# A change to a kernel

A Trainium2 kernel in raw Bass. Each change is traced through the code before it is run; then its result is given, and at the end why.

## The inputs

From the reference program:

~~~python
D_MODEL = 1024
BATCH = 1
SEQ = 256
DEPTH = 2
HEAD_DIM = 64
ATTN_WIDTH = D_MODEL // 2
N_Q_HEADS = ATTN_WIDTH // HEAD_DIM
N_KV_HEADS = 2
GQA_GROUP = N_Q_HEADS // N_KV_HEADS
KV_WIDTH = N_KV_HEADS * HEAD_DIM
WINDOW = 128
BLOCK = 128
N_BUCKETS = 32
MAX_DISTANCE = 128
SSM_GROUP_CH = 16
SSM_WIDTH = D_MODEL // 2
SSM_GROUPS = SSM_WIDTH // SSM_GROUP_CH
SSM_STATE = 64
DT_MIN = 1e-3
DT_MAX = 1e-1
N_BRANCHES = 2
IN_COLS = ATTN_WIDTH + 2 * KV_WIDTH + SSM_WIDTH + N_BRANCHES * D_MODEL
D_FF = 2816
N_EXPERTS = 8
TOP_K = 2
D_FF_EXPERT = 3584
N_DENSE = (DEPTH + 1) // 2
N_MOE = DEPTH // 2
PLE_DIM = 256
DEEPNORM_ALPHA = (2 * DEPTH) ** 0.25
DEEPNORM_BETA = (8 * DEPTH) ** -0.25
LN_EPS = 1e-5
NEG_INF = -1e30
kernel_name = "hybrid_swa_s5_moe_deepnorm"
~~~

The reference program's inputs, by name, type and shape:

~~~text
x: float32 [1, 256, 1024]
p: float32 [2, 1, 256, 256]
rel_bias: float32 [32, 8]
w_in: float32 [2, 1024, 3328]
attn_sinks: float32 [2, 8]
ssm_lambda_re: float32 [2, 32, 64]
ssm_lambda_im: float32 [2, 32, 64]
ssm_log_dt: float32 [2, 32]
ssm_b_re: float32 [2, 32, 64, 16]
ssm_b_im: float32 [2, 32, 64, 16]
ssm_c_re: float32 [2, 32, 16, 64]
ssm_c_im: float32 [2, 32, 16, 64]
ssm_d: float32 [2, 512]
w_glu: float32 [2, 512, 512]
b_glu: float32 [2, 512]
w_branch_attn: float32 [2, 512, 1024]
w_branch_ssm: float32 [2, 512, 1024]
w_out: float32 [2, 1024, 1024]
ln1_g: float32 [2, 1024]
ln1_b: float32 [2, 1024]
ffn_w_gate_up: float32 [1, 1024, 5632]
ffn_w_down: float32 [1, 2816, 1024]
moe_router: float32 [1, 1024, 8]
moe_w_gate_up: float32 [1, 8, 1024, 7168]
moe_w_down: float32 [1, 8, 3584, 1024]
ple_w_proj: float32 [2, 256, 1024]
ple_w_gate: float32 [2, 1024, 1024]
ln2_g: float32 [2, 1024]
ln2_b: float32 [2, 1024]
~~~

## The kernel

This version passes the check below. Parts that the changes do not touch are left out, as marked.

~~~python
from contextlib import ExitStack
import numpy as np
import concourse.bass as bass
from concourse import mybir
F32 = mybir.dt.float32
F32R = mybir.dt.float32r
I32 = mybir.dt.int32
U32 = mybir.dt.uint32
ALU = mybir.AluOpType
ACT = mybir.ActivationFunctionType
AX = mybir.AxisListType.X
P = 128
D = 1024
SEQ = 256
DEPTH = 2
KD = D // P
NB = SEQ // P
HEADS, HD, BUCKETS = 8, 64, 32
AW = 512
KA = AW // P
SG, SCH, SST = 32, 16, 64
ST = SG * SST // P
# ... lines 23 to 60 left out
def program(nc, x, xT_in, pT_in, relb, hot_in, const_in, sinks, lre_in, lim_in, ldt_in, b_in, c_in,
# ... lines 62 to 64 left out
    with ctx:
# ... lines 66 to 81 left out
        small = place("small", [P, 40, 32])
# ... lines 83 to 90 left out
        bias = place("bias", [P, HEADS, SEQ])
        phase = place("phase", [P, 2, 2, 4, SEQ])
        bmat = place("bmat", [P, DEPTH, 2, 4, P])
        cmat = place("cmat", [P, 2, DEPTH * ST, 32])
        ptm = place("ptm", [P, 2, 512])
# ... lines 96 to 134 left out
        def cut(n, *dims, reset=None):
            if reset is not None:
# ... lines 137 to 145 left out
        qT = cut(4 * SEQ, 4)
# ... lines 147 to 150 left out
        lg = cut(4 * SEQ, 4)
        pr = cut(8 * P, 8)
# ... lines 153 to 163 stand in the diff
        assert at[0] <= ARENA
        craw = cut(2 * DEPTH * ST * 32, 2, reset=0)
        relb_sb = cut(HEADS * P, HEADS)
        hot_sb = cut(BIAS_W)
        rows = arena[:, PROBS_AT:PROBS_AT + HEADS * BIAS_W].rearrange("p (h m) -> p h m", h=HEADS)
        def sm(i, n=32, j=0):
            return small[:, i, j:j + n]
        (LRE, LIM, LDT, DT, RR, TH, K1, K2, SN, SH, CS, NR, NI, DEN, CRE, CIM) = range(16)
        PWR, PWI = 16, 24
        sm_d, sm_hb = sm(32, 8), sm(33, 8)
# ... lines 174 to 180 stand in the diff
        selm = small[:, 39, 0:16].rearrange("p (a b) -> p a b", a=2)
        oh = small[:, 33, 8:24].rearrange("p (a b) -> p a b", a=2)
        topf = small[:, 32, 8:24].rearrange("p (a b) -> p a b", a=2)
        gts = sm(35, 6, 20)
        cnt = sm(36, 2, 12)
        psum = ctx.enter_context(nc.psum_tensor("psum", [P, 8, 512], F32))
        bank = [psum[:, i, :] for i in range(8)]
# ... lines 188 to 197 left out
        prep_in, const_dma, x_dma, bias_dma = sem("prep_landed"), sem("const_landed"), sem("x_landed"), sem("bias_moved")
        angle_dma, table_dma, xT_dma = sem("state_parameters_landed"), sem("bias_tables_landed"), sem("transposed_input_landed")
        powers_ready, bias_banks = sem("powers_ready"), (7, 6, 5, 4)
        bias_ps, bias_row, bias_out = sem("bias_row_ready"), sem("bias_row_copied"), sem("bias_row_stored")
# ... lines 202 to 204 left out
        params_ready, phase_ready, phase_used = sem("params_ready"), sem("phase_ready"), sem("phase_used")
# ... lines 206 to 208 left out
        rot_ready, rot_used, xs_ready, y_full, y_free = (sem("rotated_back"), sem("rotated_back_used"), sem("states_ready"),
                                                         sem("y_full"), sem("y_free"))
# ... lines 211 to 214 left out
        soft_in, soft_exp, probs = sem("logits_ready"), sem("exp_ready"), sem("probs_ready")
# ... lines 216 to 227 left out
        def arrived(eng, u):
            eng.wait_ge(landed[u % RING], 16 * (u // RING + 1))
# ... lines 230 to 241 left out
        def make_hi(eng, u, laps=0):
            n = split_index(u)
            eng.wait_ge(landed[u % RING], 16 * (u // RING + 1) + laps * 16)
            if n >= SPLIT:
                eng.wait_ge(halves_used, n - SPLIT + 1 + laps * RING)
            eng.activation(wh[:, u % SPLIT, :], ring[:, u % RING, :], ACT.Copy).then_inc(hi_ready, 1)
        def make_lo(eng, u, laps=0):
            eng.wait_ge(hi_ready, split_index(u) + 1 + laps * RING)
            eng.tensor_tensor(wl[:, u % SPLIT, :], ring[:, u % RING, :], wh[:, u % SPLIT, :].bitcast(F32),
                              ALU.subtract).then_inc(lo_ready, 1)
        class Chain:
            def __init__(self, eng, s):
                self.eng, self.sem, self.n, self.base = eng, s, 0, 0
            def link(self, ins):
# ... lines 256 to 261 stand in the diff
            def krows(w, k, n=2):
# ... lines 263 to 270 stand in the diff
            yield krows(w_pp[l], 0)
            yield from (krows(w_pg[l], k) for k in range(0, KD, 2))
        @block.sync
        def _(sp):
            for row, src in ((LDT, ldt_in), (LIM, lim_in), (LRE, lre_in)):
                sp.dma_start(small[:, row, :], src).then_inc(angle_dma, 16)
# ... lines 277 to 290 left out
            def small_loads():
                for dst, src in ((bmat[:].rearrange("p a b c d -> p (a b c d)"), b_in), (craw.rearrange("p a b -> p (a b)"), c_in),
                                 (sm_d, d_in), (sm_hb, bglu_in), (sink, sinks)):
                    sp.dma_start(dst, src).then_inc(prep_in, 16)
                sp.dma_start(cst[:], const_in[:, :]).then_inc(const_dma, 16)
            def skew_bias():
                sp.wait_ge(bias_row, HEADS)
# ... lines 298 to 300 left out
                sp.dma_start(bias[:], flat.rearrange("h (q m) -> q h m", m=BIAS_W - 1)[:, :, 0:SEQ]).then_inc(bias_dma, 16)
# ... lines 302 to 339 left out
            sp.wait_ge(unit_used, DEPTH * PLAIN_UNITS)
# ... lines 341 to 367 left out
        def _(pe):
# ... lines 369 to 386 left out
            def bias_rows(turn):
                if turn == 0:
                    pe.wait_ge(table_dma, 32)
                for n, b in enumerate(bias_banks):
                    h = 4 * turn + n
                    if turn:
                        pe.wait_ge(bias_row, h - 3)
# ... lines 394 to 396 left out
            for l in range(DEPTH):
                U, G = l * (DENSE_UNITS + FFN_UNITS), l * GEMM_GROUPS
                state = {"u": U, "g": G}
                if l:
                    pe.wait_ge(xT_ready, 4)
                def project(kind):
                    u, g = state["u"], state["g"]
                    w = slot(u, KD)
                    arrived(pe, u)
                    b = open_group(g)
                    for t in range(2):
                        for q, m in ((0, HD), (HD, HD)) if kind == "kv" else ((0, P),):
                            for k in range(KD):
                                mm = pe.matmul(b[q:q + m, t * SEQ:(t + 1) * SEQ], w[:, k, t * m:(t + 1) * m], xT[:, k, :],
                                               start=(k == 0), stop=(k == KD - 1))
                    mm.then_inc(g_full, 1)
                    state["g"] += 1
                    if kind == "kv":
                        b = open_group(g + 1)
                        for t in range(NB):
                            for k in range(KD):
                                mm = pe.matmul(b[:, t * P:(t + 1) * P], xT[:, k, t * P:(t + 1) * P], w[:, k, P:2 * P],
                                               start=(k == 0), stop=(k == KD - 1))
                        mm.then_inc(g_full, 1)
                        state["g"] += 1
                    pe.drain().then_inc(unit_used, 1)
                    state["u"] += 1
                def input_states(b):
                    if b == 0:
                        pe.wait_ge(u_ready, 2 * (l + 1))
                        pe.wait_ge(prep_in, 80)
                    if 8 * l + b >= 1:
                        pe.wait_ge(bu_free, 8 * l + b)
                    for t in range(2):
                        i = 2 * b + t
                        q, c = 32 * (i % 4), i // 4
                        for ri in range(2):
                            mm = pe.matmul(bank[2 + t][:, ri * SEQ:(ri + 1) * SEQ], bmat[q:q + 32, l, ri, c, :],
                                           uT[q:q + 32, c, :], start=True, stop=True)
                    mm.then_inc(bu_full, 1)
                def output_states(b):
# ... lines 438 to 443 stand in the diff
                    for t in range(2):
                        i = 2 * b + t
                        q = 32 * (i % 4)
                        for ri in range(2):
                            mm = pe.matmul(bank[4][q:q + 32, 0:SEQ], cmat[:, ri, l * ST + i, :],
                                           xs[:, ri, t * SEQ:(t + 1) * SEQ], start=(ri == 0), stop=(ri == 1))
                    mm.then_inc(y_full, 1)
                def scores(i):
# ... lines 452 to 458 stand in the diff
                    for j in range(4):
                        h = 4 * kv + j
                        q = HD * (h % 2)
                        mm = pe.matmul(halves(5 + j % 2)[:, j // 2, SEQ - keys:SEQ], qT[q:q + HD, h // 2, n * P:(n + 1) * P],
                                       kT[q:q + HD, kv, 0:keys], start=True, stop=True)
                    mm.then_inc(sc_full, 1)
                def transpose_probs(i):
                    n = i // 2
                    if i == 0:
                        pe.wait_ge(const_dma, 16)
                    pe.wait_ge(probs, 4 * l + i + 1)
                    for j in range(4):
                        for s in range(1 - n, 2):
                            mm = pe.transpose(bank[5 + j // 2][:, (2 * (j % 2) + s) * P:(2 * (j % 2) + s + 1) * P],
                                              lg[:, j, s * P:(s + 1) * P], ident)
                    mm.then_inc(pt_full, 1)
                def attend(i):
                    n, kv = i // 2, i % 2
                    pe.wait_ge(pt_ready, 4 * l + i + 1)
                    if 4 * l + i >= 1:
                        pe.wait_ge(a_ready, 4 * l + i)
                    for j in range(4):
                        blocks = range(1 - n, 2)
                        for s in blocks:
                            mm = pe.matmul(bank[7][HD * (j % 2):HD * (j % 2) + HD, (j // 2) * P:(j // 2 + 1) * P],
                                           vt[:, s - 1 + n, kv * HD:(kv + 1) * HD], pr[:, 2 * j + s, :],
                                           start=(s == blocks[0]), stop=(s == 1))
                    mm.then_inc(av_full, 1)
                project("u")
                if l == 0:
                    bias_rows(0)
                project("u")
# ... lines 491 to 518 stand in the diff
                w = slot(u, KA)
                for m in range(4):
                    if m % 2 == 0:
                        b = open_group(g + m // 2)
                    for k in range(KA):
                        mm = pe.matmul(b[:, (m % 2) * SEQ:(m % 2 + 1) * SEQ], w[:, k, m * P:(m + 1) * P], ga[:, k, :],
                                       start=(k == 0), stop=(k == KA - 1))
# ... lines 526 to 532 stand in the diff
                    arrived(pe, u + i)
                for c in range(KD):
                    b = open_group(g + c)
                    for s, act in ((0, aT), (1, sT)):
# ... lines 537 to 669 left out
            def project(j, o, u, it):
                for kk in (0, 4):
                    pe.wait_ge(lo_ready, split_index(u) + 1 + it * EXPERT_UNITS)
                    for k in range(4):
                        mm = product(bank[HIDDEN_BANKS[j % 2][o]], xgh[:, kk + k, :], xgl[:, kk + k, :], u, 4, k, 0, 512,
                                     kk + k == 0, kk + k == KD - 1)
                    if o and kk:
                        mm.then_inc(h_full, 1)
                        pe.drain().then_inc(halves_used, 1)
                    else:
                        mm.then_inc(halves_used, 1)
                    u += 1
# ... lines 682 to 741 left out
            project(0, 0, order_first[("g", 0)], 0)
            project(0, 1, order_first[("u", 0)], 0)
            project(1, 0, order_first[("g", 1)], 0)
# ... lines 745 to 750 left out
        def _(act):
            act.wait_ge(exp_in, 1)
            act.activation(sm(SN), sm(TH), ACT.Sin).then_inc(exp_out, 1)
            act.activation(sm(SH), sm(TH), ACT.Sin, scale=0.5).then_inc(exp_out, 1)
            def copy_rows(turn):
                for n, b in enumerate(bias_banks):
                    h = 4 * turn + n
                    act.wait_ge(bias_ps, h + 1)
                    act.activation(rows[:, h, :], bank[b][:, 0:BIAS_W], ACT.Copy).then_inc(bias_row, 1)
            for l in range(DEPTH):
                G = l * GEMM_GROUPS
                gate = [0]
                def group(g):
# ... lines 764 to 776 stand in the diff
                        act.wait_ge(av_full, 4 * l + i)
                    n = i // 2
                    for j in range(2):
                        src = bank[5 + j][:, :].rearrange("p (h s n) -> p h s n", h=2, s=2)
                        dst = pr[:, 4 * j:4 * j + 4, :].rearrange("p (h s) n -> p h s n", h=2)
                        ins = act.activation(dst[:, :, 1 - n:, :], src[:, :, 1 - n:, :], ACT.Copy)
                    ins.then_inc(pt_ready, 1)
                def copy_attended(i):
                    n, kv = i // 2, i % 2
                    act.wait_ge(av_full, 4 * l + i + 1)
                    src = bank[7][:, 0:2 * P].rearrange("p (c n) -> p c n", c=2)
                    act.activation(aT[:, 2 * kv:2 * kv + 2, n * P:(n + 1) * P], src, ACT.Copy).then_inc(a_ready, 1)
# ... lines 789 to 794 left out
                for g in (2, 3):
                    src = group(g)
                    act.activation(qT[:, 2 * (g - 2):2 * (g - 1), :], src, ACT.Copy, scale=HD ** -0.5).then_inc(qk_ready, 1)
# ... lines 798 to 801 left out
                act.nop().then_inc(g_free[0], 1)
                act.wait_ge(g_full, G + 6)
# ... lines 804 to 816 stand in the diff
                    ins.then_inc(glu_th, 1)
# ... lines 818 to 823 stand in the diff
                        act.wait_ge(g_full, g + 1)
                        b, q = i // 2, i % 2
                        src = bank[g % 2][:, :].rearrange("p (k n) -> p k n", k=4)
                        act.activation(dst[:, 4 * q:4 * q + 4, b * P:(b + 1) * P], src, ACT.Copy).then_inc(done, 1)
                        if done is xT_ready:
                            act.wait_ge(done, n0 + i + 1)
                            act.nop().then_inc(g_free[g % 2], 1)
                U = l * (DENSE_UNITS + FFN_UNITS) + PLAIN_UNITS
# ... lines 832 to 840 left out
                if l == 1:
                    act.wait_ge(soft_in, 2 * 4 * DEPTH + 1)
                    act.activation(gts[:, 0:2], gts[:, 0:2], ACT.Exp).then_inc(soft_exp, 1)
# ... lines 844 to 849 left out
                for o, b in enumerate(OUT_BANKS):
                    ins = act.activation(pth[:, o, :], bank[b][:, :], ACT.Tanh, scale=0.5)
                ins.then_inc(pg_th, 1)
# ... lines 853 to 946 left out
        def _(pool):
# ... lines 948 to 951 left out
                    pool.wait_ge(ln_used, 2 * n)
                pool.dma_start(lnp[:], ln_in[n]).then_inc(ln_dma, 16)
# ... lines 954 to 1000 stand in the diff
                    pool.dma_start(pT[:], pT_in[1].rearrange("(k p) n -> p k n", p=P)).then_inc(pt_dma, 16)
                else:
# ... lines 1003 to 1007 left out
        def _(dve):
            c = Chain(dve, dve_step)
            link = c.link
            def exp_accurate(dst, src, t1, t2, t3):
                link(dve.tensor_scalar(t1, src, -87.0, 88.0, ALU.max, ALU.min))
                link(dve.tensor_scalar(t2, t1, 1.4426950408889634, 12582912.0, ALU.mult, ALU.add))
                link(dve.tensor_scalar(t2, t2, -12582912.0, None, ALU.add))
                link(dve.scalar_tensor_tensor(out=t1, in0=t2, scalar=-0.693359375, in1=t1, op0=ALU.mult, op1=ALU.add))
                link(dve.scalar_tensor_tensor(out=t1, in0=t2, scalar=2.12194440e-4, in1=t1, op0=ALU.mult, op1=ALU.add))
                link(dve.tensor_scalar(t3, t1, 1 / 5040.0, 1 / 720.0, ALU.mult, ALU.add))
                for co in (1 / 120.0, 1 / 24.0, 1 / 6.0, 0.5, 1.0, 1.0):
                    link(dve.tensor_tensor(t3, t3, t1, ALU.mult))
                    link(dve.tensor_scalar(t3, t3, co, None, ALU.add))
                link(dve.tensor_scalar(t2, t2, 127.0, 8388608.0, ALU.add, ALU.mult))
                link(dve.tensor_copy(t1.bitcast(I32), t2))
                link(dve.tensor_tensor(dst, t3, t1, ALU.mult))
            dve.wait_ge(angle_dma, 48)
            exp_accurate(sm(DT), sm(LDT), sm(NR), sm(NI), sm(DEN))
            link(dve.tensor_tensor(sm(TH), sm(LIM), sm(DT), ALU.mult))
            link(dve.tensor_scalar(sm(K1), sm(TH), 0.15915494309189535, 12582912.0, ALU.mult, ALU.add))
            link(dve.tensor_scalar(sm(K1), sm(K1), -12582912.0, None, ALU.add))
            for part in (6.28125, 1.9340515136718750e-3, 1.2556659146e-06):
                link(dve.scalar_tensor_tensor(out=sm(TH), in0=sm(K1), scalar=-part, in1=sm(TH), op0=ALU.mult, op1=ALU.add))
            dve.tensor_scalar(sm(TH), sm(TH), -3.1415925, 3.1415925, ALU.max, ALU.min).then_inc(exp_in, 1)
            dve.wait_ge(exp_out, 2)
            link(dve.tensor_tensor(sm(CS), sm(SH), sm(SH), ALU.mult))
            link(dve.tensor_scalar(sm(CS), sm(CS), -2.0, 1.0, ALU.mult, ALU.add))
            dve.tensor_copy(sm(PWR), sm(CS))
            link(dve.tensor_copy(sm(PWI), sm(SN)))
            for j in range(7):
                a, b = sm(PWR + j), sm(PWI + j)
                dve.tensor_tensor(sm(K1), a, a, ALU.mult)
                dve.tensor_tensor(sm(K2), b, b, ALU.mult)
                link(dve.tensor_tensor(sm(PWI + j + 1), a, b, ALU.mult))
# ... lines 1042 to 1077 stand in the diff
                        link(dve.bn_stats(stat[:, h, :], src[:, b, h * 512:(h + 1) * 512]))
                    link(dve.bn_aggr(mv, stat))
                    dve.tensor_scalar(veps, mv[:, 1:2], EPS, None, ALU.add).then_inc(var_ready, 1)
                    dve.wait_ge(rstd_ready, NB * n + b + 1)
                    link(dve.tensor_scalar(dst[:, b, :], src[:, b, :], mv[:, 0:1], rstd, ALU.subtract, ALU.mult))
# ... lines 1083 to 1088 left out
            def route():
# ... lines 1090 to 1095 left out
                dve.tensor_tensor(gts[:, 0:2], top[:, :, 1], top[:, :, 0], ALU.subtract).then_inc(soft_in, 1)
                dve.wait_ge(soft_exp, 8 * DEPTH + 1)
                link(dve.tensor_scalar(gts[:, 2:4], gts[:, 0:2], 1.0, None, ALU.add))
                link(dve.reciprocal(gts[:, 2:4], gts[:, 2:4]))
# ... lines 1100 to 1109 left out
            def assign_slots():
# ... lines 1111 to 1115 left out
                link(dve.tensor_reduce(cnt[:, 0:1], bank[2][:, 16:24], AX, ALU.max))
                link(dve.tensor_scalar(cnt[:, 0:1], cnt[:, 0:1], float(P), float(NE), ALU.is_gt, ALU.mult))
                link(dve.tensor_scalar(cnt[:, 0:1], cnt[:, 0:1], float(NE - 1), None, ALU.add))
                dve.nop().then_inc(routed, 1)
                dve.tensor_copy(npass[0:1, 0:1], cnt[0:1, 0:1]).then_inc(pass_ready, 1)
                dve.wait_ge(pass_ready, 1)
# ... lines 1122 to 1132 stand in the diff
                    dve.wait_ge(bu_full, n + 1)
                    re, im = psum[:, 2:4, 0:SEQ], psum[:, 2:4, SEQ:2 * SEQ]
                    p4 = prod.rearrange("p a (t n) -> p a t n", t=2)
                    c4, s4 = phase[:, pn % 2, 0, t0:t0 + 2, :], phase[:, pn % 2, 1, t0:t0 + 2, :]
                    dve.tensor_tensor(p4[:, 0], re, c4, ALU.mult)
                    dve.tensor_tensor(p4[:, 1], im, s4, ALU.mult)
                    dve.tensor_tensor(p4[:, 2], im, c4, ALU.mult)
                    dve.tensor_tensor(p4[:, 3], re, s4, ALU.mult).then_inc(bu_free, 1)
                    dve.wait_ge(bu_free, n + 1)
                    dve.tensor_tensor(vw[:, 0, :], prod[:, 0, :], prod[:, 1, :], ALU.add)
                    link(dve.tensor_tensor(vw[:, 1, :], prod[:, 2, :], prod[:, 3, :], ALU.subtract))
                    for t in range(2):
                        i = l * ST + 2 * b + t
                        for ri in range(2):
# ... lines 1147 to 1152 stand in the diff
                    dve.tensor_tensor(rot[:, 1, :], vw[:, 3, :], si, ALU.mult)
                    dve.tensor_tensor(rot[:, 2, :], vw[:, 2, :], si, ALU.mult)
# ... lines 1155 to 1160 stand in the diff
                    dve.wait_ge(sc_full, 4 * l + i + 1)
                    if l == 0 and i == 0:
                        dve.wait_ge(bias_dma, 16)
                    if 4 * l + i >= 1:
                        dve.wait_ge(pt_full, 4 * l + i)
                    for j in range(2):
                        h = 4 * kv + j
                        ins = dve.tensor_tensor(lg[:, j:4:2, o:], halves(5 + j)[:, :, o:], bias[:, h:h + 3:2, o:], ALU.add)
                    link(ins)
                    link(dve.tensor_reduce(mx, lg[:, :, o:], AX, ALU.max))
# ... lines 1171 to 1182 stand in the diff
                                      ALU.mult).then_inc(probs, 1)
                def skip_term(ch):
                    dve.wait_ge(y_full, 8 * l + 2 * ch + 2)
# ... lines 1186 to 1195 stand in the diff
                dve.wait_ge(gelu_th, l + 1)
                link(dve.scalar_tensor_tensor(out=ga, in0=ga, scalar=1.0, in1=yT, op0=ALU.add, op1=ALU.mult))
# ... lines 1198 to 1203 stand in the diff
                    g = 16 + k
                    dve.wait_ge(g_full, G + g + 1)
# ... lines 1206 to 1217 left out
                for o, b in enumerate(OUT_BANKS):
                    part = xa[:, o // 2, (o % 2) * 512:(o % 2 + 1) * 512]
                    link(dve.scalar_tensor_tensor(out=part, in0=bank[b][:, :], scalar=0.5, in1=part, op0=ALU.mult, op1=ALU.add))
                U = l * (DENSE_UNITS + FFN_UNITS) + PLAIN_UNITS
                dve.wait_ge(pT_hi, l + 1)
                dve.tensor_tensor(pTl[:], pT[:], pTh[:].bitcast(F32), ALU.subtract).then_inc(pT_lo, 1)
                make_lo(dve, U)
                layer_norm(2 * l, xa, xb)
                if l == 1:
                    dve.wait_ge(rt_hi, 1)
                    dve.tensor_tensor(rtl[:], rt, rth[:].bitcast(F32), ALU.subtract).then_inc(rt_lo, 1)
                for i in range(4):
# ... lines 1230 to 1232 left out
                    part = (slice(None), slice(4 * q, 4 * q + 4), slice(b * P, (b + 1) * P))
                    dve.tensor_tensor(xTl[part], bank[g % 2][:, :].rearrange("p (k n) -> p k n", k=4), xTh[part].bitcast(F32),
                                      ALU.subtract).then_inc(xT_lo, 1)
# ... lines 1236 to 1247 left out
                for o, b in enumerate((0, 1, 4, 7)):
                    part = xa[:, o // 2, (o % 2) * 512:(o % 2 + 1) * 512]
                    link(dve.scalar_tensor_tensor(out=ptmp[:], in0=pth[:, o, :], scalar=1.0, in1=bank[b][:, :], op0=ALU.add, op1=ALU.mult))
                    link(dve.scalar_tensor_tensor(out=part, in0=ptmp[:], scalar=0.5, in1=part, op0=ALU.mult, op1=ALU.add))
                if l == 1:
# ... lines 1253 to 1255 left out
                    for b in range(NB):
                        dve.tensor_scalar(pick[:, b, :], iota, posm[:, b, 0:1], None, ALU.is_equal)
                        ins = dve.tensor_scalar(pickw[:, b, :], iota, posm[:, b, 0:1], comb[:, b, 0:1], ALU.is_equal, ALU.mult)
                    ins.then_inc(pick_ready, 1)
# ... lines 1260 to 1266 left out
                def hidden_lo(i, par):
                    dve.wait_ge(hid_hi, i)
                    dve.tensor_tensor(hidl[:, par, :], hff[:], hidh[:, par, :].bitcast(F32), ALU.subtract).then_inc(h_ready, 1)
                    dve.wait_ge(h_ready, i)
                if l == 0:
# ... lines 1272 to 1289 left out
                    for o, b in enumerate(OUT_BANKS):
                        part = xa[:, o // 2, (o % 2) * 512:(o % 2 + 1) * 512]
# ... lines 1292 to 1296 left out
            def picks(n):
                for b in range(NB):
                    slot = posm[:, b, bass.ds(n, 1)]
                    dve.tensor_scalar(pick[:, b, :], iota, slot, None, ALU.is_equal)
                    ins = dve.tensor_scalar(pickw[:, b, :], iota, slot, comb[:, b, bass.ds(n, 1)], ALU.is_equal, ALU.mult)
                ins.then_inc(pick_ready, 1)
            def gathered_lo(x0, n, it):
                for half in range(2):
                    dve.wait_ge(xg_ready, n + half + 1)
                    x = x0 + half
                    dve.tensor_tensor(xgl[:, 4 * half:4 * half + 4, :], bank[5 + x % 2][:, :].rearrange("p (a b) -> p a b", a=4),
                                      xgh[:, 4 * half:4 * half + 4, :].bitcast(F32), ALU.subtract).then_inc(xg_lo, 1)
# ... lines 1309 to 1316 left out
            def hidden_lo(i, x, it):
                dve.wait_ge(hT_ready, it * ESTEPS + i + 1)
                dve.tensor_tensor(hidl[:, i % 2, :], bank[5 + x % 2][:, :], hidh[:, i % 2, :].bitcast(F32),
                                  ALU.subtract).then_inc(hT_lo, 1)
                dve.wait_ge(hT_lo, it * ESTEPS + i + 1)
                dve.nop().then_inc(x_free[x % 2], 1)
            def expert(it, last):
# ... lines 1324 to 1346 left out
                for o in range(2):
                    g = x + 1 + o
                    dve.wait_ge(x_full, it * SLOT_GROUPS + g + 1 + EARLY)
                    part = xa[:, 0, o * 512:(o + 1) * 512]
                    link(dve.tensor_tensor(part, bank[5 + g % 2][:, :], part, ALU.add))
                    dve.nop().then_inc(x_free[g % 2], 1)
                for o in range(2):
                    dve.wait_ge(spread_full, 2 * it + o + 1)
                    part = xa[:, 1, o * 512:(o + 1) * 512]
                    dve.tensor_tensor(part, bank[2 + o][:, :], part, ALU.add).then_inc(outer_added, 1)
# ... lines 1357 to 1420 left out
~~~

## The check

Each version is built for the chip and then run in the instruction-level simulator with its race detector on. The run must end, and the outputs must be finite and agree with the reference within bounds. A version can fail by a data race, a semaphore race, a deadlock, NaN or inf, wrong values, a read of memory that it has not written, or a refusal by the build. The simulator fills memory that was never written with NaN and refuses most reads of bytes that still belong to an earlier tile.

## Change 1, to the kernel above

~~~diff
--- before.py
+++ after.py
@@ -153,11 +153,10 @@
         aT = cut(4 * SEQ, 4)
         assert at[0] - PROBS_AT >= HEADS * BIAS_W
         yT = cut(4 * SEQ, 4)
-        ga = qT
-        sT = lg
         prod = cut(4 * 2 * SEQ, 4)
         vw = cut(4 * 2 * SEQ, 4)
         rot = cut(4 * 2 * SEQ, 4)
+        ga, sT = (prod[:, 2 * i:2 * i + 2, :].rearrange("p a (t n) -> p (a t) n", t=2) for i in range(2))
         xs = cut(2 * 2 * SEQ, 2)
         mT = rot.rearrange("p a b -> p (a b)").rearrange("p (a b) -> p a b", a=KD)
         mtmp = prod.rearrange("p a b -> p (a b)")[:, 0:2 * SEQ].rearrange("p (a b) -> p a b", a=2)
@@ -174,7 +173,7 @@
         sink = sm(34, 16)
         stat = small[:, 35, 0:12].rearrange("p (a b) -> p a b", a=2)
         mv, veps, rstd, half_neg = sm(35, 2, 12), sm(35, 1, 14), sm(35, 1, 15), sm(35, 1, 16)
-        mx, esk, den = sm(36, 4), sm(36, 4, 4), sm(36, 4, 8)
+        mx, esk, den, neg_mx = sm(36, 4), sm(36, 4, 4), sm(36, 4, 8), sm(36, 4, 16)
         sm_t = small[:, 37, 0:32]
         lgt = small[:, 38, 0:16].rearrange("p (a b) -> p a b", a=2)
         top = small[:, 38, 16:32].rearrange("p (a b) -> p a b", a=2)
@@ -256,6 +255,32 @@
                 ins.then_inc(self.sem, 1)
                 self.n += 1
                 self.eng.wait_ge(self.sem, self.base + self.n)
+        def phases(eng, link, tmp, l, ch):
+            n = 4 * l + ch
+            co, si = phase[:, n % 2, 0], phase[:, n % 2, 1]
+            eng.memset(co[:, :, 0:1], 1.0)
+            link(eng.memset(si[:, :, 0:1], 0.0))
+            for j in range(8):
+                k = 1 << j
+                s0 = l * ST + 4 * ch
+                wr = small[:, PWR + j, s0:s0 + 4].unsqueeze(2).to_broadcast([P, 4, k])
+                wi = small[:, PWI + j, s0:s0 + 4].unsqueeze(2).to_broadcast([P, 4, k])
+                t1, t2 = (tmp[:, i, 0:4 * k].rearrange("p (a b) -> p a b", a=4) for i in range(2))
+                eng.tensor_tensor(co[:, :, k:2 * k], co[:, :, 0:k], wr, ALU.mult)
+                eng.tensor_tensor(t1, si[:, :, 0:k], wi, ALU.mult)
+                eng.tensor_tensor(si[:, :, k:2 * k], si[:, :, 0:k], wr, ALU.mult)
+                link(eng.tensor_tensor(t2, co[:, :, 0:k], wi, ALU.mult))
+                eng.tensor_tensor(co[:, :, k:2 * k], co[:, :, k:2 * k], t1, ALU.subtract)
+                link(eng.tensor_tensor(si[:, :, k:2 * k], si[:, :, k:2 * k], t2, ALU.add))
+        def states(eng, l, b):
+            n = 8 * l + b
+            eng.wait_ge(rot_ready, n + 1)
+            if n:
+                eng.wait_ge(y_full, n)
+            eng.tensor_tensor(xs[:, 0, :], rot[:, 0, :], rot[:, 1, :], ALU.subtract).then_inc(xs_ready, 1)
+            eng.tensor_tensor(xs[:, 1, :], rot[:, 2, :], rot[:, 3, :], ALU.add).then_inc(xs_ready, 1)
+        def vector_states(l, b):
+            return l == 0 and 2 <= b <= 5
         def dense_units(l):
             def cols(w, c, n=256):
                 return w.rearrange("(k p) n -> p k n", p=P)[:, :, c:c + n]
@@ -263,8 +288,9 @@
                 return w.rearrange("(k p) n -> p k n", p=P)[:, k:k + n, :]
             wi = w_in[l]
             yield from (cols(wi, c) for c in (768, 1024, 0, 256, 512))
-            yield from (cols(wi, c) for c in range(1280, 3328, 256))
+            yield from (cols(wi, c) for c in range(1280, 3072, 256))
             yield cols(w_glu[l], 0, 512)
+            yield cols(wi, 3072)
             yield from (cols(w_ba[l], c, 512) for c in (0, 512))
             yield from (cols(w_bs[l], c, 512) for c in (0, 512))
             yield from (krows(w_out[l], k) for k in range(0, KD, 2))
@@ -438,6 +464,7 @@
                     c = b // 2
                     if b == 0:
                         pe.wait_ge(params_ready, 1)
+                        pe.wait_ge(bias_row, HEADS)
                     pe.wait_ge(xs_ready, 2 * (8 * l + b + 1))
                     if b % 2 == 0 and 4 * l + c >= 1:
                         pe.wait_ge(y_free, 4 * l + c)
@@ -452,7 +479,6 @@
                     n, kv = i // 2, i % 2
                     if i == 0:
                         pe.wait_ge(qk_ready, 4 * (l + 1))
-                        pe.wait_ge(bias_row, HEADS)
                     if 4 * l + i >= 1:
                         pe.wait_ge(pt_ready, 4 * l + i)
                     keys = SEQ if n else P
@@ -491,28 +517,26 @@
                 if l == 0:
                     bias_rows(1)
                 input_states(0)
-                project("q"), project("q"), project("kv")
+                project("q")
                 input_states(1)
-                scores(0)
+                project("q")
+                input_states(2), output_states(0)
+                project("kv")
+                input_states(3), output_states(1), scores(0)
                 project("g")
-                output_states(0), input_states(2)
+                input_states(4), output_states(2)
                 project("g")
-                transpose_probs(0), output_states(1), input_states(3)
+                transpose_probs(0), input_states(5), output_states(3)
                 project("g")
-                attend(0), scores(1)
+                attend(0), scores(1), input_states(6), output_states(4)
                 project("g")
-                output_states(2), input_states(4)
+                transpose_probs(1), input_states(7), output_states(5)
                 project("g")
-                transpose_probs(1), output_states(3), input_states(5)
+                attend(1), scores(2), output_states(6)
                 project("g")
-                attend(1), scores(2)
+                transpose_probs(2), output_states(7)
                 project("g")
-                output_states(4), input_states(6)
-                project("g")
-                transpose_probs(2), output_states(5), input_states(7)
                 attend(2), scores(3)
-                output_states(6), output_states(7)
-                transpose_probs(3), attend(3)
                 u, g = state["u"], state["g"]
                 arrived(pe, u)
                 pe.wait_ge(gelu_ready, l + 1)
@@ -526,7 +550,11 @@
                     if m % 2:
                         mm.then_inc(g_full, 1)
                 pe.drain().then_inc(unit_used, 1)
-                u, g = u + 1, g + 2
+                state["u"], state["g"] = u + 1, g + 2
+                transpose_probs(3)
+                project("g")
+                attend(3)
+                u, g = state["u"], state["g"]
                 pe.wait_ge(a_ready, 4 * (l + 1))
                 pe.wait_ge(s_ready, l + 1)
                 for i in range(4):
@@ -764,13 +792,16 @@
                     act.wait_ge(g_full, G + g + 1)
                     return halves(g % 2)
                 def gates():
-                    g = 6 + gate[0]
+                    g = 6 + gate[0] if gate[0] < 7 else 15
                     act.activation(gth[:, 2 * gate[0]:2 * gate[0] + 2, :], group(g), ACT.Tanh, scale=0.5).then_inc(g_free[g % 2], 1)
                     gate[0] += 1
                 def exp_probs(i):
                     act.wait_ge(soft_in, 2 * (4 * l + i + 1))
                     act.activation(esk, esk, ACT.Exp).then_inc(soft_exp, 1)
-                    act.activation(lg[:, :, (1 - i // 2) * P:], lg[:, :, (1 - i // 2) * P:], ACT.Exp).then_inc(soft_exp, 1)
+                    for j in range(4):
+                        part = lg[:, j, (1 - i // 2) * P:]
+                        ins = act.activation(part, part, ACT.Exp, bias=neg_mx[:, j:j + 1], accum_out=den[:, j:j + 1])
+                    ins.then_inc(soft_exp, 1)
                 def copy_probs(i):
                     act.wait_ge(pt_full, 4 * l + i + 1)
                     if 4 * l + i >= 1:
@@ -804,13 +835,16 @@
                 act.activation(vt, bank[1][:, 0:2 * P].rearrange("p (a b) -> p a b", a=2), ACT.Copy).then_inc(qk_ready, 1)
                 act.wait_ge(qk_ready, 4 * l + 4)
                 act.nop().then_inc(g_free[1], 1)
-                gates(), exp_probs(0), gates(), copy_probs(0), gates(), copy_attended(0), gates(), exp_probs(1), gates()
-                copy_probs(1), gates(), copy_attended(1), gates(), exp_probs(2), gates(), copy_probs(2), copy_attended(2)
-                exp_probs(3), copy_probs(3), copy_attended(3)
+                gates()
+                exp_probs(0), gates(), copy_probs(0), gates(), copy_attended(0)
+                exp_probs(1), gates(), copy_probs(1), gates(), copy_attended(1)
+                exp_probs(2), gates(), copy_probs(2)
                 act.wait_ge(gelu_in, l + 1)
                 act.activation(ga, ga, ACT.Tanh, scale=GELU_C).then_inc(gelu_th, 1)
+                gates(), copy_attended(2)
+                exp_probs(3)
                 for m in range(4):
-                    g = 14 + m // 2
+                    g = 13 + m // 2
                     act.wait_ge(g_full, G + g + 1)
                     ins = act.activation(uT[:, m, :], bank[g % 2][:, (m % 2) * SEQ:(m % 2 + 1) * SEQ], ACT.Tanh,
                                          bias=sm_hb[:, 4 * l + m:4 * l + m + 1], scale=0.5)
@@ -818,6 +852,7 @@
                     if m % 2:
                         act.wait_ge(glu_th, 4 * l + m + 1)
                         act.nop().then_inc(g_free[g % 2], 1)
+                copy_probs(3), gates(), copy_attended(3)
                 def turned(g0, dst, done, n0, next_reader=None):
                     for i in range(4):
                         g = G + g0 + i
@@ -954,47 +989,27 @@
             pool.dma_start(pT[:], pT_in[0].rearrange("(k p) n -> p k n", p=P)).then_inc(pt_dma, 16)
             load_ln(0)
             pool.wait_ge(powers_ready, 1)
-            def phases(l, ch):
+            def make_phases(l, ch):
                 n = 4 * l + ch
                 if n >= 2:
                     pool.wait_ge(phase_used, 2 * (n - 1))
-                co, si = phase[:, n % 2, 0], phase[:, n % 2, 1]
-                pool.memset(co[:, :, 0:1], 1.0)
-                c.link(pool.memset(si[:, :, 0:1], 0.0))
-                for j in range(8):
-                    k = 1 << j
-                    s0 = l * ST + 4 * ch
-                    wr = small[:, PWR + j, s0:s0 + 4].unsqueeze(2).to_broadcast([P, 4, k])
-                    wi = small[:, PWI + j, s0:s0 + 4].unsqueeze(2).to_broadcast([P, 4, k])
-                    t1, t2 = ptm[:, 0, 0:4 * k].rearrange("p (a b) -> p a b", a=4), ptm[:, 1, 0:4 * k].rearrange("p (a b) -> p a b", a=4)
-                    pool.tensor_tensor(co[:, :, k:2 * k], co[:, :, 0:k], wr, ALU.mult)
-                    pool.tensor_tensor(t1, si[:, :, 0:k], wi, ALU.mult)
-                    pool.tensor_tensor(si[:, :, k:2 * k], si[:, :, 0:k], wr, ALU.mult)
-                    c.link(pool.tensor_tensor(t2, co[:, :, 0:k], wi, ALU.mult))
-                    pool.tensor_tensor(co[:, :, k:2 * k], co[:, :, k:2 * k], t1, ALU.subtract)
-                    c.link(pool.tensor_tensor(si[:, :, k:2 * k], si[:, :, k:2 * k], t2, ALU.add))
+                phases(pool, c.link, ptm, l, ch)
                 pool.nop().then_inc(phase_ready, 1)
-            def states(l, b):
-                n = 8 * l + b
-                pool.wait_ge(rot_ready, n + 1)
-                if n:
-                    pool.wait_ge(y_full, n)
-                pool.tensor_tensor(xs[:, 0, :], rot[:, 0, :], rot[:, 1, :], ALU.subtract).then_inc(xs_ready, 1)
-                pool.tensor_tensor(xs[:, 1, :], rot[:, 2, :], rot[:, 3, :], ALU.add).then_inc(xs_ready, 1)
             def root(n):
                 for b in range(NB):
                     pool.wait_ge(var_ready, NB * n + b + 1)
                     pool.tensor_tensor(rstd, veps, half_neg, ALU.pow).then_inc(rstd_ready, 1)
-            phases(0, 0), phases(0, 1)
+            make_phases(0, 1)
             for l in range(DEPTH):
                 for b in range(8):
-                    states(l, b)
+                    if not vector_states(l, b):
+                        states(pool, l, b)
                     if b % 2 and b // 2 + 2 < 4:
-                        phases(l, b // 2 + 2)
+                        make_phases(l, b // 2 + 2)
                 root(2 * l)
                 load_ln(2 * l + 1)
                 if l == 0:
-                    phases(1, 0), phases(1, 1)
+                    make_phases(1, 0), make_phases(1, 1)
                     root(1)
                     load_ln(2)
                     pool.wait_ge(pT_lo, 1)
@@ -1042,36 +1057,38 @@
                 dve.tensor_tensor(sm(PWR + j + 1), sm(K1), sm(K2), ALU.subtract)
                 link(dve.tensor_scalar(sm(PWI + j + 1), sm(PWI + j + 1), 2.0, None, ALU.mult))
             dve.nop().then_inc(powers_ready, 1)
+            phases(dve, link, vw, 0, 0)
             link(dve.tensor_tensor(sm(K1), sm(LRE), sm(DT), ALU.mult))
             exp_accurate(sm(RR), sm(K1), sm(NR), sm(NI), sm(DEN))
-            link(dve.tensor_tensor(sm(NR), sm(RR), sm(CS), ALU.mult))
-            link(dve.tensor_scalar(sm(NR), sm(NR), -1.0, None, ALU.add))
-            link(dve.tensor_tensor(sm(NI), sm(RR), sm(SN), ALU.mult))
-            link(dve.tensor_tensor(sm(DEN), sm(LRE), sm(LRE), ALU.mult))
-            link(dve.tensor_tensor(sm(K1), sm(LIM), sm(LIM), ALU.mult))
-            link(dve.tensor_tensor(sm(DEN), sm(DEN), sm(K1), ALU.add))
-            link(dve.reciprocal(sm(DEN), sm(DEN)))
-            link(dve.tensor_tensor(sm(CRE), sm(NR), sm(LRE), ALU.mult))
-            link(dve.tensor_tensor(sm(K1), sm(NI), sm(LIM), ALU.mult))
-            link(dve.tensor_tensor(sm(CRE), sm(CRE), sm(K1), ALU.add))
-            link(dve.tensor_tensor(sm(CRE), sm(CRE), sm(DEN), ALU.mult))
-            link(dve.tensor_tensor(sm(CIM), sm(NI), sm(LRE), ALU.mult))
-            link(dve.tensor_tensor(sm(K1), sm(NR), sm(LIM), ALU.mult))
-            link(dve.tensor_tensor(sm(CIM), sm(CIM), sm(K1), ALU.subtract))
-            link(dve.tensor_tensor(sm(CIM), sm(CIM), sm(DEN), ALU.mult))
-            dve.wait_ge(prep_in, 80)
-            wide = [P, DEPTH * ST, 32]
-            cr, ci = (craw[:, r, :].rearrange("p (a b) -> p a b", b=32) for r in range(2))
-            kr, ki = (sm(r).unsqueeze(2).to_broadcast(wide) for r in (CRE, CIM))
-            sc = prod.rearrange("p a b -> p (a b)")[:, 0:DEPTH * ST * 32].rearrange("p (a b) -> p a b", b=32)
-            link(dve.tensor_tensor(cmat[:, 0], cr, kr, ALU.mult))
-            link(dve.tensor_tensor(sc, ci, ki, ALU.mult))
-            link(dve.tensor_tensor(cmat[:, 0], cmat[:, 0], sc, ALU.subtract))
-            link(dve.tensor_tensor(cmat[:, 1], cr, ki, ALU.mult))
-            link(dve.tensor_tensor(sc, ci, kr, ALU.mult))
-            link(dve.tensor_tensor(cmat[:, 1], cmat[:, 1], sc, ALU.add))
-            link(dve.tensor_scalar(cmat[:, 1], cmat[:, 1], -1.0, None, ALU.mult))
-            dve.tensor_scalar(sm_hb, sm_hb, 0.5, None, ALU.mult).then_inc(params_ready, 1)
+            def output_parameters():
+                link(dve.tensor_tensor(sm(NR), sm(RR), sm(CS), ALU.mult))
+                link(dve.tensor_scalar(sm(NR), sm(NR), -1.0, None, ALU.add))
+                link(dve.tensor_tensor(sm(NI), sm(RR), sm(SN), ALU.mult))
+                link(dve.tensor_tensor(sm(DEN), sm(LRE), sm(LRE), ALU.mult))
+                link(dve.tensor_tensor(sm(K1), sm(LIM), sm(LIM), ALU.mult))
+                link(dve.tensor_tensor(sm(DEN), sm(DEN), sm(K1), ALU.add))
+                link(dve.reciprocal(sm(DEN), sm(DEN)))
+                link(dve.tensor_tensor(sm(CRE), sm(NR), sm(LRE), ALU.mult))
+                link(dve.tensor_tensor(sm(K1), sm(NI), sm(LIM), ALU.mult))
+                link(dve.tensor_tensor(sm(CRE), sm(CRE), sm(K1), ALU.add))
+                link(dve.tensor_tensor(sm(CRE), sm(CRE), sm(DEN), ALU.mult))
+                link(dve.tensor_tensor(sm(CIM), sm(NI), sm(LRE), ALU.mult))
+                link(dve.tensor_tensor(sm(K1), sm(NR), sm(LIM), ALU.mult))
+                link(dve.tensor_tensor(sm(CIM), sm(CIM), sm(K1), ALU.subtract))
+                link(dve.tensor_tensor(sm(CIM), sm(CIM), sm(DEN), ALU.mult))
+                dve.wait_ge(prep_in, 80)
+                wide = [P, DEPTH * ST, 32]
+                cr, ci = (craw[:, r, :].rearrange("p (a b) -> p a b", b=32) for r in range(2))
+                kr, ki = (sm(r).unsqueeze(2).to_broadcast(wide) for r in (CRE, CIM))
+                sc = prod.rearrange("p a b -> p (a b)")[:, 0:DEPTH * ST * 32].rearrange("p (a b) -> p a b", b=32)
+                link(dve.tensor_tensor(cmat[:, 0], cr, kr, ALU.mult))
+                link(dve.tensor_tensor(sc, ci, ki, ALU.mult))
+                link(dve.tensor_tensor(cmat[:, 0], cmat[:, 0], sc, ALU.subtract))
+                link(dve.tensor_tensor(cmat[:, 1], cr, ki, ALU.mult))
+                link(dve.tensor_tensor(sc, ci, kr, ALU.mult))
+                link(dve.tensor_tensor(cmat[:, 1], cmat[:, 1], sc, ALU.add))
+                link(dve.tensor_scalar(cmat[:, 1], cmat[:, 1], -1.0, None, ALU.mult))
+                dve.tensor_scalar(sm_hb, sm_hb, 0.5, None, ALU.mult).then_inc(params_ready, 1)
             def layer_norm(n, src, dst):
                 for b in range(NB):
                     for h in range(2):
@@ -1122,11 +1139,11 @@
             for l in range(DEPTH):
                 G = l * GEMM_GROUPS
                 dve.wait_ge(u_ready, 2 * (l + 1))
-                def scan_states(b):
+                def scan_states(b, between=None):
                     ch, n = b // 2, 8 * l + b
                     pn = 4 * l + ch
-                    if b % 2 == 0:
-                        dve.wait_ge(phase_ready, pn + 1)
+                    if b % 2 == 0 and pn:
+                        dve.wait_ge(phase_ready, pn)
                     t0 = 2 * (b % 2)
                     co = phase[:, pn % 2, 0, t0:t0 + 2, :].rearrange("p a b -> p (a b)")
                     si = phase[:, pn % 2, 1, t0:t0 + 2, :].rearrange("p a b -> p (a b)")
@@ -1147,6 +1164,8 @@
                             ins = dve.tensor_tensor_scan(vw[:, 2 + ri, t * SEQ:(t + 1) * SEQ], small[:, RR, i:i + 1].to_broadcast([P, SEQ]),
                                                          vw[:, ri, t * SEQ:(t + 1) * SEQ], 0.0, ALU.mult, ALU.add)
                     link(ins)
+                    if between is not None:
+                        normalise(between)
                     if n:
                         dve.wait_ge(xs_ready, 2 * n)
                     dve.tensor_tensor(rot[:, 0, :], vw[:, 2, :], co, ALU.mult)
@@ -1155,6 +1174,8 @@
                     dve.tensor_tensor(rot[:, 3, :], vw[:, 3, :], co, ALU.mult).then_inc(rot_ready, 1)
                     dve.wait_ge(rot_ready, n + 1)
                     dve.nop().then_inc(phase_used, 1)
+                    if vector_states(l, b):
+                        states(dve, l, b)
                 def logits(i):
                     n, kv = i // 2, i % 2
                     o = (1 - n) * P
@@ -1171,12 +1192,10 @@
                     sk = sink[:, 8 * l + 4 * kv:8 * l + 4 * kv + 4]
                     link(dve.tensor_tensor(mx, mx, sk, ALU.max))
                     dve.tensor_tensor(esk, sk, mx, ALU.subtract).then_inc(soft_in, 1)
-                    dve.tensor_tensor(lg[:, :, o:], lg[:, :, o:], mx.unsqueeze(2).to_broadcast([P, 4, SEQ - o]),
-                                      ALU.subtract).then_inc(soft_in, 1)
+                    dve.tensor_scalar(neg_mx, mx, -1.0, None, ALU.mult).then_inc(soft_in, 1)
                 def normalise(i):
                     o = (1 - i // 2) * P
                     dve.wait_ge(soft_exp, 2 * (4 * l + i + 1))
-                    link(dve.tensor_reduce(den, lg[:, :, o:], AX, ALU.add))
                     link(dve.tensor_tensor(den, den, esk, ALU.add))
                     link(dve.reciprocal(den, den))
                     dve.tensor_tensor(lg[:, :, o:], lg[:, :, o:], den.unsqueeze(2).to_broadcast([P, 4, SEQ - o]),
@@ -1186,10 +1205,12 @@
                     link(dve.scalar_tensor_tensor(out=yT[:, ch, :], in0=uT[:, ch, :], scalar=sm_d[:, 4 * l + ch:4 * l + ch + 1],
                                                   in1=bank[4][:, 0:SEQ], op0=ALU.mult, op1=ALU.add))
                     dve.nop().then_inc(y_free, 1)
-                scan_states(0), scan_states(1), logits(0), scan_states(2), normalise(0), scan_states(3)
-                logits(1), skip_term(0), scan_states(4), normalise(1), scan_states(5), skip_term(1)
-                logits(2), scan_states(6), normalise(2), scan_states(7), skip_term(2)
-                logits(3), normalise(3), skip_term(3)
+                scan_states(0)
+                if l == 0:
+                    output_parameters()
+                scan_states(1), scan_states(2), skip_term(0), scan_states(3), logits(0)
+                scan_states(4, between=0), skip_term(1), scan_states(5), logits(1)
+                scan_states(6, between=1), skip_term(2), scan_states(7), logits(2), normalise(2), skip_term(3)
                 link(dve.tensor_tensor(ga, yT, yT, ALU.mult))
                 link(dve.tensor_scalar(ga, ga, 0.044715, 1.0, ALU.mult, ALU.add))
                 dve.tensor_tensor(ga, ga, yT, ALU.mult).then_inc(gelu_in, 1)
@@ -1198,6 +1219,7 @@
                 dve.tensor_scalar(ga, ga, 0.5, None, ALU.mult).then_inc(gelu_ready, 1)
                 dve.wait_ge(gelu_ready, l + 1)
                 link(dve.tensor_scalar(yT, ga, 0.5, None, ALU.mult))
+                logits(3), normalise(3)
                 dve.wait_ge(glu_th, 4 * (l + 1))
                 dve.scalar_tensor_tensor(out=sT, in0=uT, scalar=1.0, in1=yT, op0=ALU.add, op1=ALU.mult).then_inc(s_ready, 1)
                 for k in range(KD):
~~~

### Trace

1. The diff, hunk by hunk.
 - `ga`, `sT` move from `qT`, `lg` to `prod` rows 0-1 and 2-3.
 - `neg_mx` is new, row 36 of `small`, columns 16-19.
 - `phases` and `states` become engine-neutral; `vector_states` selects l=0, b=2..5.
 - `dense_units` puts the GLU unit before the last gate unit.
 - The `bias_row` wait moves from `scores` to `output_states`.
 - PE order is rewritten; GLU takes groups 13 and 14, the last gate 15.
 - ACT: gate index, exp with `bias` and `accum_out`, new order.
 - Pool: no phase 0, no states 2..5 of layer 0.
 - DVE: builds phase 0, defers `output_parameters`, reorders scans, `logits`, `normalise`, `skip_term`.

2. Aliases. `prod` is [P,4,512]; each pair of rows becomes [P,4,256], contiguous (steps 512 and 256 merge). Does `mtmp` hit `sT`? `mtmp` is flat 0:512, row 0; `sT` is rows 2-3. It overlaps only `ga`, whose last PE read is the GLU matmul; `sT` waits `glu_th`, and the `g = 16 + k` groups come later. The last scan's reads of `prod` precede the first `ga` write on DVE through links. `rot` (`mT`) is separate. Closed.

3. Small rows. `mx` 0:4, `esk` 4:8, `den` 8:12, `cnt` 12:14, `neg_mx` 16:20: disjoint among printed names. The omitted lines 188-197 may name others; no printed name collides.

4. Phase 0 on DVE. Scratch `vw[:, i, 0:4*k]` peaks at k=128, 512 floats, exactly one row. At j=7 the row is `PWR + 7` = 23, `PWI + 7` = 31, both written and linked before. Four products end with a link, then two updates with a link, so t1 and t2 are complete when read. `vw` lies beyond `aT` and so beyond `rows`. Scan 0 uses `vw` after these links.

5. `phase_ready`. Pool now makes n = 1,2,...,7, one increment each; DVE waits `pn` only if nonzero: pn=1 needs 1, pn=7 needs 7. Pool's n=2 overwrites slot 0, written by DVE; `phase_used` >= 2 comes after scans 0 and 1. For n=3 it is >= 4. Counts agree.

6. Late `output_parameters`. It reads `craw` at arena offset 0 after scan 0; could another writer reach those bytes sooner? Formerly PE `input_states(1)` waited `bu_free` 1, after the parameters. Now `bu_free` 1 precedes them. But `input_states(2)` needs `bu_free` 2 from scan 1, after the parameters, and `output_states(0)` waits `params_ready`; both precede `project("kv")` and all gates. Only the second q group sits between, and both q groups were formerly issued before `input_states(1)`, hence with no printed order after the parameters even then. The omitted cut lines hide offsets, but this move exposes no q write anew. `sc` is `prod` rows 0-1, free once scan 0's links pass. `RR` is computed before scan 0, and the scratch rows K1, NR, NI, DEN are untouched by it. `sm_hb` is first used in GLU, later.

7. `states` across engines, layer 0. Pool raises `xs_ready` to 4. DVE scan 2 waits 4 before writing `rot`, so its own increments (6, 8, 10, 12 for b=2..5) follow. Scan 6 waits 12 before `rot_ready` 7, which Pool needs for b=6. No two incrementers are unordered. `xs` overwrite waits `y_full` n on either engine. `rot_ready` n+1 is waited before DVE reads `rot`.

8. Can DVE now hang on `y_full`? Layer 0:
 - b=2 needs `y_full` 2: PE runs `input_states(2)`, `output_states(0)`, kv, `input_states(3)` (`bu_free` 3, already given by scan 2), `output_states(1)` (xs 4 from Pool). Available.
 - `skip_term(0)` gives `y_free` 1; b=3 needs `y_full` 3: g6, `input_states(4)` (`bu_free` 4), `output_states(2)` (xs 6, `y_free` 1). Available.
 - b=4 needs `y_full` 4, behind `transpose_probs(0)`, which needs `probs` 1. `scan_states(4, between=0)` runs `normalise(0)` before the states. Its `soft_exp` 2 comes from ACT after the gate of g6. Available.
 - b=5 needs `y_full` 5: g8, `attend(0)` (`pt_ready` 1, ACT after g7), `scores(1)`, `input_states(6)` (`bu_free` 6), `output_states(4)` (`y_free` 2 from `skip_term(1)`). Available.
 - Scan 6 does `normalise(1)`; `transpose_probs(1)`, `output_states(5)` follow; Pool b=6 gets `y_full` 6. Scan 7 has `bu_full` 8 and xs 14. 
 - `logits(2)` needs `sc_full` 3, behind g10 and `attend(1)`; ACT has freed g8 and done `copy_probs(1)`. `skip_term(3)` needs `y_full` 8, behind `transpose_probs(2)`, fed by `normalise(2)` just before.
 Layer 1 differs only in that Pool does the states, with the same `y_full` values offset by 8.

9. Tail. DVE gives `gelu_in`; ACT has run g11 and `copy_probs(2)`, so tanh runs; PE passes g12 (g10 freed), `attend(2)`, `scores(3)`. GLU g13 needs g11 freed, g14 needs g12 freed: ACT `gates()` after tanh. `exp_probs(3)` needs `logits(3)`, issued before DVE waits `glu_th`. `transpose_probs(3)` takes `probs` 4, g15 needs g13 freed, `attend(3)` needs `copy_probs(3)`. No cycle. Gates: PE issues seven (6..12) plus g15; ACT makes 1+2+2+1+1+1 = 8, and index 7 maps to 15. Units: range(1280,3072,256) is seven, GLU, then 3072, the same total and PE's order. The last gate tanh precedes ACT's `copy_attended(3)`, whose `a_ready` PE waits for before group 16.

10. Banks. Is the bias copy still protected? `output_states(0)` writes bank 4, a bias bank, and now waits `bias_row` 8; `scores` on banks 5/6 and `attend` on 7 follow on PE. Banks 2/3 are guarded by `bu_free`, bank 4 by `y_free`, 5/6 by `pt_ready` and `probs`, 7 by `a_ready`. The Trainium skill's PSUM page has same-bank access by two engines as an error; each pair here has a semaphore.

11. Softmax. `soft_in` still rises by 2, `soft_exp` by 2, so 17 in the router stands. `neg_mx` reads linked `mx`; `lg` is linked before. ACT computes exp(lg + bias) as the skill's ScalarE page defines, per head slice [P,128 or 256], the accumulator output summing along the free dimension into `den` [P,1]. DVE adds `esk` once. Is `den` overwritten early? `logits(i+1)` always follows `normalise(i)` on DVE, and links separate them. Masked entries stay hugely negative and give zero. The increment rides the fourth activation; ScalarE is strict FIFO, so the earlier three are ahead of it. `lg` is not rewritten before `pt_full`.

12. GLU writes `uT`: PE `input_states(7)` and DVE `skip_term(3)` precede `gelu_ready`, which precedes GLU groups. Closed.

13. Weighing. No failure met. The riskiest new access is `xs` written by two engines, closed by `dve.wait_ge(xs_ready, 2 * n)` together with `eng.wait_ge(y_full, n)`. Residual doubt lies in omitted arena cuts around `craw` and hidden names in row 36. The forecast is that the version passes.

Verdict before the run: it passes the check (chance of passing: 82 in 100).

### Result

The version passed the check.

## Why change 1 passed

A near version failed with a data race:

~~~text
PsumBankConflict: PSUM bank conflict (core 0): PE WRITE(psum) and the earlier Activation READ(psum) both use PSUM bank 4, partitions 0-31, and nothing orders them: the earlier instruction is Activation instruction #12 and engine PE is only synchronized with Activation instructions through #8.
Prior Instruction I-4679 : ACT Activation wait:S[bias_row_ready]>=8 out=[dt.float32@arena_67_set+9600:[[18952, 128], [1, 384]]] in=[dt.float32@psum_set+2048:[[4096, 128], [1, 384]], 0, 1, 0] func=ActivationFunctionType.Copy  update:S[bias_row_copied]++1
[cut]
~~~

From that version to this one:

~~~diff
--- before.py
+++ after.py
@@ -465,4 +465,5 @@
                     if b == 0:
                         pe.wait_ge(params_ready, 1)
+                        pe.wait_ge(bias_row, HEADS)
                     pe.wait_ge(xs_ready, 2 * (8 * l + b + 1))
                     if b % 2 == 0 and 4 * l + c >= 1:
@@ -479,5 +480,4 @@
                     if i == 0:
                         pe.wait_ge(qk_ready, 4 * (l + 1))
-                        pe.wait_ge(bias_row, HEADS)
                     if 4 * l + i >= 1:
                         pe.wait_ge(pt_ready, 4 * l + i)
~~~

The fragile place is PSUM bank 4. `bias_banks` is `(7, 6, 5, 4)`, so in turn 1 of `bias_rows` head 7 goes to bank 4, and ACT copies it out in `copy_rows` under `act.wait_ge(bias_ps, h + 1)`, that is >= 8. `output_states(0)` later writes `bank[4][q:q + 32, 0:SEQ]`, with q = 0 first.

Before the change, `scores(0)` stood ahead of `output_states(0)` on PE, so the wait inside `scores` covered both. Now `output_states(0)` is issued first. The added `pe.wait_ge(bias_row, HEADS)` in its `b == 0` branch requires all 8 copies. `scores` and `attend`, on banks 5, 6 and 7, still follow it on PE.

The near version left that wait in `scores`. Its message names a PE write and an earlier Activation read of bank 4, partitions 0-31; the prior instruction waits `bias_row_ready` >= 8 and increments `bias_row_copied`. That is head 7's copy. PE was synchronized only through Activation #8, and the copy is #12.

The deciding rule is in both the message and the skill's PSUM page: accesses by two engines to one bank and quadrant must be ordered. The simulator pass settles nothing about the chip.

The trace in hindsight. The forecast was right. Step 10 decided it: it names `output_states(0)` on bank 4, the wait for 8, and `scores` and `attend` following.

False in step 8: "Layer 1 differs only in that Pool does the states". Layer 1 also skips `output_parameters()`, and its `output_states(0)` waits `y_free` 4, where layer 0 has no such wait. The conclusion stands.

Steps 3, 6 and 13 left doubts over unseen names in row 36 and unseen arena cuts; step 11 took the masked values from unseen data. The pass shows no fault there under the simulator. Step 13 ranked `xs` as riskiest, while the near run shows bank 4 failing when one wait is left in place.

To carry over. When a reorder moves one PSUM writer ahead of another on an engine, check whether a wait in the formerly earlier one also protected the bank of the one moved ahead, and carry the wait to the new first user.
